# A change to a kernel

A Trainium2 kernel in Tile. Each change is traced through the code before it is run; then its result is given, and at the end why.

## The inputs

From the reference program:

~~~python
D_MODEL = 1024
BATCH = 1
SEQ = 512
DEPTH = 1
D_RNN = 1344
RNN_BLOCKS = 16
RNN_BLOCK_W = D_RNN // RNN_BLOCKS
RNN_CONV_W = 4
LRU_C = 8.0
N_HEADS = 16
N_KV = 4
HEAD_DIM = 64
GROUP = N_HEADS // N_KV
CMP_LEN = 32
CMP_STRIDE = 16
CMP_HIDDEN = 128
SEL_LEN = 64
N_SELECT = 16
WINDOW = 512
Q_BLOCK = 64
D_FF = 3 * D_MODEL
FFN_CONV_W = 3
EPS = 1e-6
NEG = -1e30
FORCE = 1e6
kernel_name = 'hybrid_rglru_nsa_convffn'
_drawn_inputs = setup_inputs
def setup_inputs(seed: int = 0) -> dict:
    key = jax.random.key(seed)
    k = jax.random.split(key, 28)
    def nrm(kk, shape, scale):
        return jax.random.normal(kk, shape, jnp.float32) * scale
    d, hd = D_MODEL, HEAD_DIM
    n_in = 2 * D_RNN + N_HEADS * hd + 6 * N_KV * hd + 3 * N_HEADS + 2 * d
    u = jax.random.uniform(k[9], (D_RNN,), jnp.float32, 0.9, 0.999)
    sg = u ** (1.0 / LRU_C)
    lam = jnp.log(sg) - jnp.log1p(-sg)
    return {
        'x': nrm(k[0], (BATCH, SEQ, d), 1.0),
        'norm1_g': 1.0 + nrm(k[1], (d,), 0.02),
        'w_in': nrm(k[2], (d, n_in), d ** -0.5),
        'rnn_conv_w': nrm(k[3], (RNN_CONV_W, D_RNN), RNN_CONV_W ** -0.5),
        'rnn_conv_b': nrm(k[4], (D_RNN,), 0.02),
        'rg_w_a': nrm(k[5], (RNN_BLOCKS, RNN_BLOCK_W, RNN_BLOCK_W), RNN_BLOCK_W ** -0.5),
        'rg_b_a': nrm(k[6], (D_RNN,), 0.02),
        'rg_w_x': nrm(k[7], (RNN_BLOCKS, RNN_BLOCK_W, RNN_BLOCK_W), RNN_BLOCK_W ** -0.5),
        'rg_b_x': nrm(k[8], (D_RNN,), 0.02),
        'lru_lambda': lam,
        'w_rnn_out': nrm(k[10], (D_RNN, d), D_RNN ** -0.5),
        'q_norm_g': 1.0 + nrm(k[11], (hd,), 0.02),
        'k_cmp_norm_g': 1.0 + nrm(k[12], (hd,), 0.02),
        'k_slc_norm_g': 1.0 + nrm(k[13], (hd,), 0.02),
        'k_win_norm_g': 1.0 + nrm(k[14], (hd,), 0.02),
        'cmp_pe_k': nrm(k[15], (CMP_LEN, hd), 0.1),
        'cmp_w1_k': nrm(k[16], (CMP_LEN * hd, CMP_HIDDEN), (CMP_LEN * hd) ** -0.5),
        'cmp_w2_k': nrm(k[17], (CMP_HIDDEN, hd), CMP_HIDDEN ** -0.5),
        'cmp_pe_v': nrm(k[18], (CMP_LEN, hd), 0.1),
        'cmp_w1_v': nrm(k[19], (CMP_LEN * hd, CMP_HIDDEN), (CMP_LEN * hd) ** -0.5),
        'cmp_w2_v': nrm(k[20], (CMP_HIDDEN, hd), CMP_HIDDEN ** -0.5),
        'w_attn_out': nrm(k[21], (N_HEADS * hd, d), (N_HEADS * hd) ** -0.5),
        'w_out': nrm(k[22], (d, d), d ** -0.5),
        'norm2_g': 1.0 + nrm(k[23], (d,), 0.02),
        'w_up': nrm(k[24], (d, 2 * D_FF), d ** -0.5),
        'ffn_conv_w': nrm(k[25], (FFN_CONV_W, 2 * D_FF), FFN_CONV_W ** -0.5),
        'ffn_conv_b': nrm(k[26], (2 * D_FF,), 0.02),
        'w_down': nrm(k[27], (D_FF, d), D_FF ** -0.5),
    }
def setup_inputs(seed=0):
    import zlib
    import numpy as np
    out = dict(_drawn_inputs(seed))
    spreads = {}
    factors = {'norm1_g': 6.662,
     'rg_b_a': 24.75,
     'rg_b_x': 8.0,
     'q_norm_g': 8.0,
     'k_cmp_norm_g': 50.155,
     'k_slc_norm_g': 8.0,
     'k_win_norm_g': 8.0,
     'cmp_pe_k': 8.0,
     'cmp_pe_v': 27.536,
     'norm2_g': 15.532,
     'ffn_conv_b': 15.375,
     'rnn_conv_b': 3.635}
    for name, (base, spread) in spreads.items():
        noise = np.random.default_rng([zlib.crc32(name.encode()), seed]).standard_normal(out[name].shape)
        drawn = base * np.exp(spread * noise) if base else spread * noise
        out[name] = jnp.asarray(drawn.astype(out[name].dtype))
    for name, factor in factors.items():
        out[name] = (out[name] * factor).astype(out[name].dtype)
    return out
~~~

## The kernel

This version passes the check below. Parts that the changes do not touch are left out, as marked.

~~~python
from contextlib import ExitStack, nullcontext
import numpy as np
import concourse.bass as bass
import concourse.tile as tile
from concourse import mybir
F32 = mybir.dt.float32
F32R = mybir.dt.float32r
I32 = mybir.dt.int32
AF = mybir.ActivationFunctionType
ALU = mybir.AluOpType
AX = mybir.AxisListType
PSUM = bass.MemoryType.PSUM
S = 512
D = 1024
D_RNN = 1344
D_FF = 3072
CH = 126
NCH = 11
NEG = -8e30
EPS = 1e-6
KO = D // 128
FC = D_FF // 128
# ... lines 23 to 26 left out
C_ID, C_ONE, C_MASK, C_CM, C_C01, C_BO, C_RM, C_HL = 0, 128, 256, 768, 896, 1024, 1026, 1030
NC_ = 1032
FILLS = [("q", 2), ("q", 3), ("qn", 1), ("k", 1), ("mga", 0), ("mga", 1), ("q", 4), ("q", 5), ("kf", 2), ("qn", 2),
         ("v", 1), ("mga", 2), ("q", 6), ("mga", 3), ("q", 7), ("qn", 3)]
# ... lines 31 to 42 stand in the diff
NPL = 6
DLAST = 2
SUM_AT, SUM_RATE = 20, ((43, 1.0), (66, 2.4), (82, 16.0), (116, 2.0), (999, 3.0))
WLEAD = 2
EARLY = "mmSSSmmSSmmm"
RNN_STEPS = ("rx0 rx1 rx2 rx3 rg0 rx4 rx5 rg1 scan0 rgate0 rgate1 rg2 rgate2 rgate3 rx6 gelu0 rx7 rgate4 rgate5 rg3 "
             "scan1 rx8 rx9 rgate6 rx10 rgate7 gelu1 rgate8 rg4 rg5 scan2 rgate9 gelu2")
# ... lines 50 to 55 stand in the diff
    p += [("w1v", 0, 1024), ("w1v", 1, 1024), ("q", 1, 1024), ("w2", 0, 192)]
    p += [("v0", 0, 912), ("v0", 1, 912), ("v0", 2, 608)]
    for k, c in FILLS:
        if k == "k":
            p += [("ks", c, 1024), ("kw", c, 1024)]
        elif k == "v":
            p += [("v1", 0, 1024), ("v1", 1, 1024)]
        elif k in ("q", "mga", "mgr"):
            p.append((k, c, 1024))
    p += [("ao", c, 1024) for c in range(8)]
# ... lines 66 to 77 stand in the diff
WIDX = {(n, c): i for i, (n, c, _) in enumerate(PLAN)}
def drain(g):
    while True:
        try:
# ... lines 82 to 86 left out
class Kern:
    def __init__(self, tc, nc, a, out):
        self.tc, self.nc, self.a, self.out = tc, nc, a, out
        self.wpos = 0
        self.wpri = 0
        self.pool_lo = False
# ... lines 93 to 99 stand in the diff
        raw = (rp or self.wp).tile([128, 1024], F32, name="wraw", bufs=1 if one else 2)
        hi = self.wp.tile([128, 1024], F32R, name="whi", bufs=3)
        lo = self.wp.tile([128, 1024], F32R, name="wlo", bufs=3)
        return raw, hi, lo
    def _wprep(self, i, rp=None, pri=None):
        nc = self.nc
        name, c, n = PLAN[i]
        more = self.rp2 if rp is None and i % 2 else None
        if name == "w2":
            raw = self.ea.tile([128, n], F32, name="w2r")
            hi, lo = (self.wp.tile([128, 1024], F32R, name=t, bufs=3) for t in ("whi", "wlo"))
        else:
# ... lines 112 to 118 stand in the diff
                 "u2": ((0, 512, s(0)), (512, 1024, s(1))),
                 "u3": ((0, 512, s(2)), (512, 1024, w[:, 512:1024]))}[name]
        else:
            q = ((0, n, w),)
        for o, e, src in q:
            dma = nc.sync.dma_start(raw[:, o:e], src)
        while self.sum_at <= i:
# ... lines 126 to 128 left out
        with self.tc.high_priority(self.wpri if pri is None else pri):
            self.last_hi = nc.scalar.copy(hi[:, :n], raw[:, :n])
            if self.pool_lo:
                for o in range(0, n, 256):
                    e = slice(o, min(o + 256, n))
                    nc.gpsimd.tensor_sub(lo[:, e], raw[:, e], hi[:, e].bitcast(F32))
            else:
                e = 512 if name == "rob" else n
                nc.vector.tensor_sub(lo[:, :e], raw[:, :e], hi[:, :e].bitcast(F32))
        if name == "rob":
            r = rows(NCH - 1)
            b = lambda x: x[:r, 512:].rearrange("p (m b c) -> p m b c", m=2, b=2)[:, :, 1]
            with self.tc.high_priority(HPRI):
                nc.vector.tensor_sub(b(hi), b(raw), b(hi).bitcast(F32))
        if name == "rg" and n == 1024:
            x = hi[:, 512:]
            with self.tc.high_priority(HPRI):
                nc.scalar.activation(x, x.bitcast(F32), AF.Copy, scale=self.cc[:, C_HL:C_HL + 1])
                nc.vector.scalar_tensor_tensor(x, lo[:, 512:].bitcast(F32), self.cc[:, C_HL + 1:C_HL + 2],
                                               x.bitcast(F32), ALU.mult, ALU.add)
        self.wready[(name, c)] = (hi, lo)
    def w(self, name, c, ahead=1):
        i = WIDX[(name, c)]
        while self.wpos <= min(i + ahead, len(PLAN) - 1):
            self._wprep(self.wpos)
            self.wpos += 1
        return self.wready.pop((name, c))
    def mm3(self, ps, wt, cols, rhs, first, last, rows=128):
        nc = self.nc
        wh, wl = (w[:rows, cols] for w in wt)
        xh, xl = (x[:rows] for x in rhs)
        nc.tensor.matmul(ps, wh, xh, start=first, stop=False)
        nc.tensor.matmul(ps, wh, xl, start=False, stop=False)
        nc.tensor.matmul(ps, wl, xh, start=False, stop=last)
    def proj_g(self, name, c):
        wt = self.w(name, c)
        ps = self.mmps()
        for k in range(KO):
            self.mm3(ps, wt, slice(128 * k, 128 * k + 128), (self.xh[:, k], self.xl[:, k]), k == 0, k == KO - 1)
            yield
        return ps
    def mmps(self):
        if self.early is None:
            return self.ps.tile([128, S], F32, name="mm", bufs=self.mmb)
        tag = EARLY[self.early]
        self.early += 1
        return self.ps.tile([128, S], F32, name="em", tag={"m": "mm", "S": "S"}[tag], bufs={"m": 2, "S": 3}[tag])
    def proj(self, name, c):
        return drain(self.proj_g(name, c))
    def split(self, hi, lo, src):
        self.nc.scalar.copy(hi, src)
        self.nc.vector.tensor_sub(lo, src, hi.bitcast(F32))
    def rsqrt(self, y, m, t):
        v = self.nc.vector
        v.tensor_scalar(y.bitcast(I32), m.bitcast(I32), -0.5, 1597463007.0, op0=ALU.mult, op1=ALU.add)
        v.tensor_mul(t, y, y)
        v.tensor_mul(t, t, m)
        v.scalar_tensor_tensor(t, t, -10.0 / 3, t, ALU.add, ALU.mult)
        v.scalar_tensor_tensor(y, t, 5.0, y, ALU.add, ALU.mult)
        v.tensor_mul(t, y, y)
        v.scalar_tensor_tensor(t, t, -0.5 * (3.0 / 8) ** 3, m, ALU.mult, ALU.mult)
        v.scalar_tensor_tensor(y, t, 1.5 * 3.0 / 8, y, ALU.add, ALU.mult)
    def norm_in(self, k, x, gcol):
        nc = self.nc
        g = self.pp[:, gcol + k:gcol + k + 1]
        nc.scalar.activation(self.xh[:, k], x, AF.Copy, scale=g)
        return nc.vector.scalar_tensor_tensor(self.xl[:, k], x, g, self.xh[:, k].bitcast(F32), ALU.mult, ALU.subtract)
    def norm_sq(self, k, x, pool):
# ... lines 197 to 200 left out
        else:
            sq = pool.tile([128, S], F32, name="sq", bufs=2)
            nc.scalar.activation(sq, x, AF.Square)
            nc.gpsimd.tensor_tensor(self.sqa, self.sqa, sq, ALU.add)
    def build(self):
        tc, nc, a = self.tc, self.nc, self.a
        tp = lambda name, **kw: tc.tile_pool(name=name, bufs=1, reuse_waits="tile", **kw)
        L = ExitStack()
        with L:
# ... lines 210 to 212 left out
            xp = self.xp = L.enter_context(tp("xp"))
            drp = self.drp = L.enter_context(tc.tile_pool(name="drp", bufs=1, space=bass.MemoryType.DRAM))
            self.mg = {}
            for n in ("mga", "mgr"):
                for c in range(8):
                    self.mg[n, c] = drp.tile([128, S], F32, name=f"{n}{c}")
# ... lines 219 to 225 left out
            self.xh = xp.tile([128, KO, S], F32R, name="xh")
            self.xl = xp.tile([128, KO, S], F32R, name="xl")
            R2 = ExitStack()
            with R2:
                with tp("at") as self.at, ExitStack() as at_ps, tc.manual_schedule(engines={mybir.EngineType.PE}):
                    self.ps = at_ps.enter_context(tp("psA", space=PSUM))
                    self.mmb = 2
# ... lines 233 to 239 left out
                    self.ot = otp.tile([128, KO, S], F32, name="ot")
# ... lines 241 to 250 left out
                self.ma = mgp.tile([128, KO, S], F32, name="ma")
                PB = ExitStack()
                self.ps = PB.enter_context(tp("psB", space=PSUM))
                self.mmb = 7
                with tp("xr") as self.xr:
                    self.attn_out()
            with tp("hgp", side="right") as self.hgp:
                self.hgh, self.hgl = {}, {}
                self.wpri = HPRI
                with tp("rnn") as self.rn:
# ... lines 261 to 268 stand in the diff
            with tp("ff") as self.ff, tc.manual_schedule(engines={mybir.EngineType.PE}):
                self.ffn()
            PB.close()
    def run(self, g):
        while True:
# ... lines 274 to 278 left out
    def norm1(self):
        nc, a, at = self.nc, self.a, self.ea
        self.queue = []
        self.gather = False
        self.ms_l = MS_L0
        x = at.tile([128, KO, S], F32, name="x")
# ... lines 285 to 287 left out
        wt = [self.wtiles(), self.wtiles()]
        n = 256
        c = [slice(n * j, n * j + n) for j in range(4)]
        for j in range(4):
            for i in range(2):
                nc.sync.dma_start(wt[i][0][:, c[j]], a["w"][i, :, c[j]])
# ... lines 294 to 298 left out
        for j in range(4):
            for i in range(2):
                k = 2 * j + i
                raw, hi, lo = wt[i]
                self.split(hi[:, c[j]], lo[:, c[j]], raw[:, c[j]])
                xl = self.norm_in(k, x[:, k], P_G1)
                if i == 1:
                    for kk in (k - 1, k):
                        for ps, w in zip(pss, wt):
                            self.mm3(ps, w[1:], slice(128 * kk, 128 * kk + 128), (self.xh[:, kk], self.xl[:, kk]),
                                     kk == 0, kk == KO - 1)
                if k == KO - 1:
# ... lines 311 to 314 left out
        for k in range(KO):
# ... lines 316 to 321 left out
            if k:
                with self.tc.issue_after(xl.ins):
                    nc.vector.tensor_tensor(sqa, sqa, sq, ALU.add)
        self.rstd2t = self.cst.tile([128, 4], F32, name="rstd2t")
        e = at.tile([128, 4, 128], F32, name="rse")
        def token_rstd():
            ms = msp[:, 0:8].rearrange("p (t c) -> p t c", t=4)
            for t in range(4):
                nc.tensor.matmul(ms[:, t], sqa[:, 128 * t:128 * t + 128], self.cc[:, C_ONE:C_ONE + 2],
# ... lines 331 to 333 left out
            with self.tc.high_priority(HPRI):
                nc.vector.tensor_scalar(m, ms[:, :, 0], 1.0 / D, EPS, op0=ALU.mult, op1=ALU.add)
                self.rsqrt(self.rstdt, m, w)
                nc.scalar.copy(e, self.rstdt.rearrange("p (t o) -> p t o", o=1).to_broadcast([128, 4, 128]))
            nc.vector.scalar_tensor_tensor(self.rstd2t, self.rstdt, 1.0 / 64, self.rstdt, ALU.mult, ALU.mult)
        def row_rstd():
# ... lines 340 to 342 left out
            with self.tc.high_priority(HPRI):
                nc.scalar.copy(self.rstd, pt)
        self.later(KO + MS1, token_rstd)
        self.later(KO + RT1, row_rstd)
        for c in range(2):
            pss.append(self.run(self.proj_g("vc", c)))
        return pss
    def before_heads(self, pss):
        nc, at = self.nc, self.at
        self.gkq = self.cst.tile([128, 3], F32, name="gkq")
        nc.vector.tensor_scalar(self.gkq, self.pp[:, P_KS:P_KS + 3], self.pp[:, P_QG:P_QG + 1], None, op0=ALU.mult)
# ... lines 354 to 373 left out
    def later(self, n, f, short=False):
        self.queue.append([n, f, short])
# ... lines 376 to 379 left out
    def due(self, n):
        while self.queue and self.queue[0][0] <= 0 and (n or not self.queue[0][2]):
# ... lines 382 to 385 left out
        return self.ps.tile(shape, F32, name="sp", tag=tag, bufs=n)
    def heads(self):
        fills = self.fills()
        self.ms_l = MS_L
        due = [0.0]
        def fill(n):
            due[0] += n
            while due[0] >= 1:
# ... lines 394 to 410 left out
        for h in range(16):
            nx = self.scores(h + 1) if h < 15 else iter(())
            at = self.attend(h, cur, mid)
            for step, ns in enumerate(STEPS):
# ... lines 415 to 420 left out
                for _ in range(ns):
                    next(nx, None)
                fill(FILL_RATE + FILL_MORE.get((h, step), 0))
            if h < 15:
                cur = drain(nx)
# ... lines 426 to 428 left out
    def fills(self):
        nc = self.nc
        for kind, c in FILLS:
            if kind == "q":
                yield from self.q_proj(c)
            elif kind == "qn":
                self.later(QN_L, lambda c=c: self.q_norm(c))
            elif kind == "k":
                yield from self.k_pair(c)
            elif kind == "kf":
                self.later(1, lambda c=c: self.k_fin(c, 0))
                self.later(4, lambda c=c: self.k_fin(c, 1))
            elif kind == "v":
                yield from self.v_pair(c)
            else:
                ps = yield from self.proj_g(kind, c)
                g = self.mgo.tile([128, S], F32, name="mgo", bufs=2)
                if kind == "mga":
                    nc.scalar.copy(g, ps)
# ... lines 448 to 451 left out
        nc, at = self.nc, self.ea
# ... lines 453 to 469 left out
        nc, at = self.nc, self.ea
        ch = getattr(self, "ch" + kind)
        ps = self.mmps()[:, 0:272].rearrange("p (s g i) -> p s g i", s=2, g=4)
# ... lines 473 to 500 left out
    def compress_out(self):
        nc, at, keep = self.nc, self.ea, self.at
        w2h, w2l = self.w("w2", 0)
        hk, (hv, hvl) = self.hk, self.hv
        ps = self.mmps()[:, 0:256].rearrange("p (g d) -> p g d", g=4)
# ... lines 506 to 514 left out
        ps = self.mmps()[:, 0:128]
# ... lines 516 to 523 left out
        def rest():
            ms = self.ps.tile([128, 128], F32, name="T", bufs=2)
            nc.tensor.matmul(ms, self.cc[:, C_ONE:C_ONE + 128], k2, start=True, stop=True)
            nc.vector.tensor_scalar(k2, ms, 1.0 / 128, EPS, op0=ALU.mult, op1=ALU.add)
            self.rsqrt(y, k2, t)
            nc.vector.scalar_tensor_tensor(kc, kc, self.gkq[:, 2:3], y, ALU.mult, ALU.mult)
            kv = kc.rearrange("p (g i) -> p g i", g=4)
            self.split(self.kcs[:, :, 0], self.kcs[:, :, 1], kv)
        self.later(2, rest)
    def head_ms(self, ps, dst):
        nc, at = self.nc, self.at
# ... lines 535 to 537 left out
        def rest():
            ms = self.short_ps([128, 4, 2])
            for t in range(4):
                nc.tensor.matmul(ms[:, t], sq[:, 128 * t:128 * t + 128], self.cc[:, C_BO:C_BO + 2], start=True, stop=True)
            nc.vector.tensor_copy(dst, ms)
        self.later(self.ms_l, rest, True)
    def head_rms(self, dst, msb, n, post):
        nc, at = self.nc, self.at
# ... lines 546 to 553 left out
        nc, at = self.nc, self.at
# ... lines 555 to 583 left out
        nc, at = self.nc, self.at
# ... lines 585 to 596 left out
        nc, at = self.nc, self.at
        ps = yield from self.proj_g("q", c)
# ... lines 599 to 613 left out
        nc, at = self.nc, self.at
# ... lines 615 to 646 left out
        nc, at = self.nc, self.at
# ... lines 648 to 650 left out
            ps = self.ps.tile([128, n], F32, name="mm", bufs=self.mmb)
# ... lines 652 to 661 left out
    def cmp_scores(self, g):
        nc, at = self.nc, self.at
        s = self.hd.tile([128, 4, 4, 32], F32, name="cs", bufs=1)
        lo = self.hd.tile([128, 4, 4, 32], F32, name="cl", bufs=1)
        for r2 in range(2):
            ps = self.ps.tile([128, 2, 4, 64], F32, name="S", bufs=3)
# ... lines 668 to 697 left out
    def cmp_probs(self, g):
        nc, at = self.nc, self.at
        p = self.cp
        T = self.ps.tile([128, S], F32, name="T", bufs=2)
# ... lines 702 to 715 left out
        nc, at = self.nc, self.at
# ... lines 717 to 729 left out
            ps = self.ps.tile([128, len(xs), n], F32, name="S", bufs=3)
# ... lines 731 to 749 left out
    def attend(self, h, s, mid):
        nc, at = self.nc, self.at
# ... lines 752 to 761 left out
        for bank in ([(0, 0)], [(0, 1), (0, 3)], [(1, 1), (1, 3)], [(1, 0)], [(0, 2), (1, 2)]):
            T = self.ps.tile([128, S], F32, name="T", bufs=2)
# ... lines 764 to 791 left out
        o = slice(64 * (h % 2), 64 * (h % 2) + 64)
        t = at.tile([128, S], F32, name="olo", tag="scr", bufs=2)
        nc.scalar.copy(t[0:64], O[64:128])
        nc.vector.tensor_tensor(self.ot[o, h // 2], O[0:64], t[0:64], ALU.add)
    def out_split(self, otl):
        self.oh = otl.tile([128, KO, S], F32R, name="oh")
        self.ol = otl.tile([128, KO, S], F32R, name="ol")
        for k in range(KO):
            self.split(self.oh[:, k], self.ol[:, k], self.ot[:, k])
    def renorm(self, k):
        nc = self.nc
        x = self.xr.tile([128, S], F32, name="xr", bufs=2)
# ... lines 804 to 806 left out
    def attn_out(self):
        nc, oh, ol = self.nc, self.oh, self.ol
        self.last_tab = self.last_exp
        for k in range(KO):
            nc.sync.dma_start(self.ma[:, k], self.mg["mga", k])
            nc.vector.tensor_mul(self.ma[:, k], self.ma[:, k], self.rstd)
            self.tab(self.ma[:, k], self.ma[:, k], AF.Sigmoid)
        for m in range(8):
            wt = self.w("ao", m)
            ps = self.ps.tile([128, S], F32, name="mm", bufs=self.mmb)
            for k in range(KO):
                self.mm3(ps, wt, slice(128 * k, 128 * k + 128), (oh[:, k], ol[:, k]), k == 0, k == KO - 1)
# ... lines 819 to 821 left out
            ins = nc.vector.tensor_mul(self.ma[:, m], ps, self.ma[:, m]).ins
            if m == 3:
                with self.tc.issue_after(ins):
                    self.c8 = self.lru_c8()
                    self.npw = self.cst.tile([128, 3 * FC + 8], F32, name="npw")
                    for j in range(3):
                        o = P_FW + (2 * j + 1) * FC
                        nc.vector.tensor_scalar(self.npw[:, j * FC:j * FC + FC], self.pp[:, o:o + FC], -1.0, None,
                                                op0=ALU.mult)
# ... lines 831 to 833 left out
    def lru_exp(self):
# ... lines 835 to 837 left out
        self.nc.vector.tensor_scalar(self.lt, lam, -1.0, None, op0=ALU.mult)
        self.nc.vector.tensor_tensor(self.lt, self.lt, lam, ALU.max)
        self.tab(self.ly, self.lt, AF.Exp, scale=-1.0)
    def lru_c8(self):
# ... lines 842 to 847 left out
        v.tensor_scalar(t, y, 2.0, None, op0=ALU.add)
# ... lines 849 to 851 left out
        v.tensor_scalar(y, t, 2.0 / 19, 2.0 / 17, op0=ALU.mult, op1=ALU.add)
        for n in range(15, 0, -2):
            v.tensor_mul(y, y, t)
            v.tensor_scalar(y, y, 2.0 / n, None, op0=ALU.add)
# ... lines 856 to 858 left out
        v.tensor_scalar(c8, t, 8.0, None, op0=ALU.mult)
        return c8
    def rnn(self):
# ... lines 862 to 866 left out
        def rx(c):
# ... lines 868 to 870 left out
            nc.scalar.copy(u[:, 3:], ps)
# ... lines 872 to 875 left out
            for j in range(3):
                nc.vector.scalar_tensor_tensor(xc, u[:, j:j + S], pc(P_CW, j * NCH + c), xc, ALU.mult, ALU.add)
            xch = rn.tile([128, S], F32R, name="xch", bufs=5)
            xcl = rn.tile([128, S], F32R, name="xcl", bufs=5)
            self.split(xch, xcl, xc)
            if (c ^ 1) < NCH:
                st[c ^ 1] = rn.tile([128, S], F32R, name="st", bufs=4)
                i = slice(0, 42) if c % 2 else slice(84, 126)
# ... lines 884 to 886 left out
        def gates(t, xs):
            wt = self.w("rg", t)
# ... lines 889 to 891 left out
            for o in range(n)[::-1]:
                for gi in range(2):
                    pss[o, gi] = self.ps.tile([128, S], F32, name="mm", bufs=self.mmb)
                    b = gi * n + o
                    self.mm3(pss[o, gi], wt, slice(128 * b, 128 * b + 128), xs[o][1:], True, n == 1, rows(2 * t + o))
            for o in range(n)[::-1]:
                c = 2 * t + o
                if n == 2:
                    for gi in range(2):
                        b = gi * n + o
                        nc.tensor.matmul(pss[o, gi], wt[0][0:126, 512 + 128 * b:640 + 128 * b], st[c][0:126],
# ... lines 903 to 908 left out
                res.append((c, r, iv))
            return res
        def scan(batch):
            av = {}
            for c, r, iv in batch:
# ... lines 914 to 918 left out
                nc.vector.scalar_tensor_tensor(r, tm, 1.0, r, ALU.add, ALU.mult)
            for c, r, iv in batch:
                self.tab(r, r, AF.Sqrt, scale=-1.0)
                nc.vector.tensor_mul(iv, iv, r)
                nc.vector.tensor_tensor_scan(iv, av[c], iv, 0.0, ALU.mult, ALU.add)
                hc[c] = iv
        def rgate(c):
            ps = self.proj("rgate", c)
            gs[c] = self.hgp.tile([128, S], F32, name="g", tag=f"l{c}")
            if c < 8:
                self.last_g = nc.scalar.copy(gs[c], ps)
            else:
                with self.tc.high_priority(HPRI):
# ... lines 932 to 934 left out
        def gelu(cs):
            for c in cs:
# ... lines 937 to 942 left out
                self.split(self.hgh[c][:n], self.hgl[c][:n], hg[:n])
                if c == NCH - 1:
                    self.hgb = self.hgp.tile([128, S], F32R, name="hgb")
                    nc.scalar.copy(self.hgb[:n], hg[:n])
# ... lines 947 to 949 left out
        for step in RNN_STEPS:
# ... lines 951 to 953 left out
            elif kind == "rg":
                hs[n] = gates(n, [xs[c] for c in range(2 * n, min(2 * n + 2, NCH))])
            elif kind == "scan":
                scan(sum((hs[t] for t in range(2 * n, 2 * n + 2)), []))
            elif kind == "rgate":
                rgate(n)
            else:
                gelu(range(4 * n, min(4 * n + 4, NCH)))
# ... lines 962 to 973 stand in the diff
            part(m, w, range(8))
        for step in MERGE:
            kind, m = step[:-1], int(step[-1])
            if kind == "roa":
                early(m)
            elif kind == "rob":
                wh, wl = self.w("rob", m)
            elif kind == "a":
                o = 256 * (m % 2)
                part(m, (wh[:, o:], wl[:, o:]), range(8, NCH - 1))
            else:
                for b, x in enumerate((self.hgh[NCH - 1], self.hgb)):
# ... lines 986 to 1010 stand in the diff
            nc.tensor.matmul(ms[:, t], self.sqa[:, 128 * t:128 * t + 128], self.cc[:, C_ONE:C_ONE + 2],
                             start=True, stop=True)
        small = lambda n: mr.tile([128, 4], F32, name=n)
        m, y, w = small("rsm"), small("rsy"), small("rsw")
        e = mr.tile([128, 4, 128], F32, name="rse")
        with self.tc.high_priority(HPRI):
            nc.vector.tensor_scalar(m, ms[:, :, 0], 1.0 / D, EPS, op0=ALU.mult, op1=ALU.add)
            self.rsqrt(y, m, w)
            nc.scalar.copy(e, y.rearrange("p (t o) -> p t o", o=1).to_broadcast([128, 4, 128]))
        ps.append(self.proj("up", FC))
        with self.tc.high_priority(HPRI):
            pt = self.ps.tile([128, S], F32, name="mm", bufs=self.mmb)
            for t in range(4):
                nc.tensor.transpose(pt[:, 128 * t:128 * t + 128], e[:, t], self.ident)
# ... lines 1025 to 1030 stand in the diff
        def first(j, h):
            if h == 0:
                self.ws[j] = self.drp.tile([128, 2048], F32, name=f"ws{j}")
            o = slice(64 * h, 64 * h + 64)
# ... lines 1035 to 1041 stand in the diff
                    first(js[n], h)
                    yield
            if 0 <= n - 1 < len(js):
                add(js[n - 1], slice(0, 64), a["wa"][js[n - 1]])
            if 0 <= n - 2 < len(js):
# ... lines 1047 to 1053 stand in the diff
        pc = lambda base, c: self.pp[:, base + c:base + c + 1]
        nu = 2 * FC
        f = [ff.tile([128, 8, S], F32, name="f0")]
        fs = lambda j: f[j // 8][:, j % 8]
        npw = self.npw
        def conv(src, c, neg=False):
            tap = lambda j: npw[:, j * FC + c - FC:j * FC + c - FC + 1] if neg else pc(P_FW, j * nu + c)
            y = ff.tile([128, S], F32, name="y", bufs=4)
            nc.scalar.activation(y, src, AF.Identity, bias=pc(P_FB, c), scale=tap(2))
            for j in (1, 0):
                n = 2 - j
                nc.vector.scalar_tensor_tensor(y[:, n:], src[:, 0:S - n], tap(j), y[:, n:], ALU.mult, ALU.add)
            return y
        def plain(c):
            ps = self.up0.pop(0) if self.up0 else self.proj("up", c)
            nc.vector.tensor_mul(ps, ps, self.rstd)
# ... lines 1070 to 1076 stand in the diff
            self.split(*SB[name], src)
        def prep(x, tmp):
            for k in range(KO):
                nc.vector.scalar_tensor_tensor(x[:, k], self.xn[:, k], pc(P_G2, k), self.rstd, ALU.mult, ALU.mult)
                if k % 4 == 3:
                    yield
            lo, hi = slice(0, 256), slice(256, 512)
            b11, b12, b21, b22 = x[:, 0:4, lo], x[:, 0:4, hi], x[:, 4:8, lo], x[:, 4:8, hi]
            t = lambda: tmp.tile([128, 4, 256], F32, name="t", bufs=3)
            op("b11", b11)
            t1 = t()
            nc.vector.tensor_sub(t1, b11, b12)
            yield
            op("t1", t1)
            t2 = t()
            nc.vector.scalar_tensor_tensor(t2, t1, -1.0, b22, ALU.mult, ALU.subtract)
            yield
            op("t2", t2)
            t3 = t()
            nc.vector.tensor_sub(t3, b22, b12)
            yield
            op("t3", t3)
            op("b22", b22)
            yield
            op("b21", b21)
            t4 = t()
            nc.vector.scalar_tensor_tensor(t4, t2, -1.0, b21, ALU.mult, ALU.subtract)
# ... lines 1104 to 1141 stand in the diff
        with self.tc.tile_pool(name="xt", bufs=1, reuse_waits="tile") as xt:
            x = xt.tile([128, KO, S], F32, name="xs")
            steps = prep(x, xt)
            for j in range(NPL):
# ... lines 1146 to 1148 left out
                gated(j, yg, plain(FC + j))
                next(steps, None)
            for _ in steps:
                pass
        f += [self.xp.tile([128, 8, S], F32, name="f" + t, tag=t) for t in ("xh", "xl")]
# ... lines 1154 to 1162 stand in the diff
    def down(self, fd, fs):
        nc = self.nc
        ps = [self.ps.tile([128, S], F32, name="mm", bufs=self.mmb) for _ in range(7)]
        ps.append(self.ps.tile([128, S], F32, name="misc"))
        ops = {}
        def get(k):
            w = self.w("dn", k, 2 if k < 2 else 1)
            h, l = (fd.tile([128, S], F32R, name=n, bufs=4) for n in ("fh", "fl"))
            nc.scalar.copy(h, fs(k))
            with self.tc.issue_after(self.last_sum.ins):
                nc.vector.tensor_sub(l, fs(k), h.bitcast(F32))
            ops[k] = (w, (h, l))
        def mm(m, k):
            w, x = ops[k]
            self.mm3(ps[m], w, slice(128 * m, 128 * m + 128), x, k == 0, k == FC - 1)
        get(0)
        get(1)
        for ms in (range(0, 4), range(4, 8)):
            for k in range(2):
                for m in ms:
                    mm(m, k)
        for k in range(2, FC - DLAST):
            get(k)
            for m in range(8):
                mm(m, k)
        for k in range(FC - DLAST, FC):
            get(k)
        for m in range(8):
            for k in range(FC - DLAST, FC):
                mm(m, k)
            o = self.ff.tile([128, S], F32, name="y", bufs=4)
            nc.vector.tensor_add(o, ps[m], self.xn[:, m])
            nc.sync.dma_start(self.out[:, m], o)
def lay_out(i):
    f = np.float32
    w_in = np.asarray(i["w_in"])
    sizes = [D_RNN, D_RNN, 1024] + [256] * 6 + [48, 1024, 1024]
    names = ["rx", "rgate", "q", "kc", "vc", "ks", "vs", "kw", "vw", "ng", "mgr", "mga"]
    wi, o = {}, 0
    for n, s in zip(names, sizes):
        wi[n] = w_in[:, o:o + s]
        o += s
    def kmaj(w):
        return w.reshape(-1, 128, w.shape[1]).transpose(1, 0, 2)
    chans = [slice(CH * c, min(CH * c + CH, D_RNN)) for c in range(NCH)]
    ro = np.zeros((128, NCH, 1024), f)
    for c, s in enumerate(chans):
        ro[:s.stop - s.start, c] = i["w_rnn_out"][s]
    def gate_block(w, co, ci):
        z = np.zeros((128, 128), f)
        for n in range(16):
            a0, a1 = max(84 * n, chans[ci].start), min(84 * n + 84, chans[ci].stop)
            b0, b1 = max(84 * n, chans[co].start), min(84 * n + 84, chans[co].stop)
            if a0 < a1 and b0 < b1:
                z[a0 - chans[ci].start:a1 - chans[ci].start, b0 - chans[co].start:b1 - chans[co].start] = \
                    w[n, a0 - 84 * n:a1 - 84 * n, b0 - 84 * n:b1 - 84 * n]
# ... lines 1219 to 1224 stand in the diff
            w = wi[n][:, chans[c]]
            if n == "rx":
                more = wi["rgate"][:, 1260:1304] if c == NCH - 1 else wi["rgate"][:, 1304 + 2 * c:1306 + 2 * c]
            else:
                more = wi["rgate"][:, 1324 + 2 * c:1326 + 2 * c]
            b = kmaj(np.concatenate([w, more], 1))
        elif n in ("q", "kc", "vc", "ks", "kw", "mgr", "mga"):
            b = kmaj(wi[n][:, 128 * c:128 * c + 128])
        elif n == "v0":
            v = np.concatenate([wi["vs"][:, :128], wi["vw"][:, :128], wi["ng"]], 1)
            b = kmaj(v)[:, 3 * c:3 * c + 3]
        elif n == "v1":
            v = np.concatenate([wi["vs"][:, 128:], wi["vw"][:, 128:]], 1)
            b = kmaj(v)[:, 4 * c:4 * c + 4]
        elif n in ("w1k", "w1v"):
            b = kmaj(np.asarray(i["cmp_w1_" + n[2]]))[:, 8 * c:8 * c + 8]
        elif n == "w2":
            w2k, w2v = np.asarray(i["cmp_w2_k"]), np.asarray(i["cmp_w2_v"])
            b = np.concatenate([w2k, w2k, w2v], 1)
        elif n == "ao":
            b = kmaj(np.asarray(i["w_attn_out"])[:, 128 * c:128 * c + 128])
        elif n == "rg":
            cs = range(2 * c, min(2 * c + 2, NCH))
            b = [gate_block(np.asarray(i[w]), co, co) for w in ("rg_w_a", "rg_w_x") for co in cs]
            if len(cs) == 2:
                for w in ("rg_w_a", "rg_w_x"):
                    for co in cs:
                        z = gate_block(np.asarray(i[w]), co, co ^ 1)
                        k = slice(84, 126) if co % 2 else slice(0, 42)
# ... lines 1254 to 1286 stand in the diff
    pp[:, P_G1:P_G1 + 8] = np.asarray(i["norm1_g"]).reshape(8, 128).T
    pp[:, P_G2:P_G2 + 8] = np.asarray(i["norm2_g"]).reshape(8, 128).T
    for col, n in ((P_KS, "k_slc_norm_g"), (P_KW, "k_win_norm_g"), (P_KC, "k_cmp_norm_g"), (P_QG, "q_norm_g")):
        pp[:, col] = np.tile(np.asarray(i[n]), 2)
    for c, s in enumerate(chans):
# ... lines 1292 to 1298 left out
    nu = 2 * FC
    for j in range(3):
        pp[:, P_FW + j * nu:P_FW + (j + 1) * nu] = np.asarray(i["ffn_conv_w"])[j].reshape(nu, 128).T
    pp[:, P_FB:P_FB + nu] = np.asarray(i["ffn_conv_b"]).reshape(nu, 128).T
    cc = np.zeros((128, NC_), f)
# ... lines 1304 to 1310 left out
    cc[:, C_CM:C_CM + 128] = np.where(ok, 0.0, NEG).reshape(128, 128)
    cc[:, C_C01:C_C01 + 128] = ok.reshape(128, 128)
# ... lines 1313 to 1317 left out
    def pe_pad(pe):
        p = np.asarray(pe).reshape(2, 8, 2, 64).transpose(2, 3, 1, 0).reshape(128, 1, 8, 2)
        z = np.zeros((128, 4, 8, 3), f)
        z[..., :2] = p
# ... lines 1322 to 1328 stand in the diff
    from concourse.bass_utils import run_bass_kernel_spmd
    nc = bacc.Bacc("TRN2", target_bir_lowering=False, num_devices=1)
    arrays = lay_out(inputs)
    aps = {k: nc.dram_tensor("in_" + k, v.shape, mybir.dt.from_np(v.dtype), kind="ExternalInput").ap()
           for k, v in arrays.items()}
    out = nc.dram_tensor("out_0", (128, KO, S), F32, kind="ExternalOutput").ap()
# ... lines 1335 to 1337 left out
    y = np.asarray(r.results[0]["out_0"])
    return np.ascontiguousarray(y.transpose(1, 0, 2).reshape(D, S).T)[None]
~~~

## The check

Each version is built for the chip and then run in the instruction-level simulator with its race detector on. The run must end, and the outputs must be finite and agree with the reference within bounds. A version can fail by a data race, a semaphore race, a deadlock, NaN or inf, wrong values, a read of memory that it has not written, or a refusal by the build. The simulator fills memory that was never written with NaN and refuses most reads of bytes that still belong to an earlier tile. Tile gives a tile its slot at its first write; tiles of one tag take their slots in the order in which the code first writes them, while other ready work may be reordered; a deadlock over slots is found when the kernel is built.

## Change 1, to the kernel above

~~~diff
--- before.py
+++ after.py
@@ -31,12 +31,12 @@
 FILLS += [("mga", 4), ("kf", 3)] + [("mga", c) for c in range(5, 8)] + [("mgr", c) for c in range(8)]
 FILL_RATE = 1.8
 PRO = 5
-FILL_MORE = {(0, 0): 2, (0, 1): 1.5, (1, 5): 0.8, (4, 0): 0.8, (4, 1): 1.5, (4, 2): 1.2, (4, 3): 0.5, (7, 3): 1, (8, 0): 2, (12, 1): 2}
+FILL_MORE = {(0, 0): 2, (0, 1): 1.5, (1, 5): 0.8, (4, 0): 0.8, (4, 1): 1.5, (4, 2): 1.2, (4, 3): 0.5, (7, 3): 1, (8, 0): 2, (12, 1): 2, (14, 5): 1, (15, 0): 1}
 FILL_CP = 1.2
 LAG = 2
 STEPS = (1, 1, 2, 2, 0, 0)
 CMP_AT, CSTEP = 3, 4
-MS_L0, MS_L, KL1, KL2, QN_L = 4, 3, 12, 14, 6
+MS_L0, MS_L, KL1, KL2, QN_L = 4, 3, 14, 16, 6
 MS1, RT1, SQ_W = 2, 8, 4
 VP0 = 4
 HPRI = 200
@@ -50,6 +50,7 @@
 RNN_STEPS = [(s.rstrip("0123456789"), int(s.lstrip("abcdefghijklmnopqrstuvwxyz"))) for s in RNN_STEPS.split()]
 MERGE = ("roa0 roa1 roa2 rob0 a0 a1 roa3 b0 b1 roa4 rob1 a2 b2 roa5 a3 b3 roa6 rob2 a4 b4 a5 b5 roa7 rob3 "
          "a6 b6 a7 b7").split()
+MP = [4 * (m % 2) + m // 2 for m in range(8)]
 def weight_plan():
     p = [("kc", 0, 1024), ("kc", 1, 1024), ("vc", 0, 1024), ("vc", 1, 1024)]
     p += [("ks", 0, 1024), ("kw", 0, 1024), ("w1k", 0, 1024), ("w1k", 1, 1024), ("q", 0, 1024)]
@@ -66,12 +67,15 @@
     p += [(k, c, 256 if (k, c) == ("rg", 5) else 1024) for k, c in RNN_STEPS if k not in ("scan", "gelu")]
     for step in MERGE:
         p += [(step[:3], int(step[3:]), 1024)] if step[:2] == "ro" else []
-    p += [("wo", c, 1024) for c in range(8)]
+    def pairs(a, b):
+        q = [("u1", a, 1024), ("u2", a, 1024)]
+        for j in range(a, b):
+            q += [("u1", j + 1, 1024), ("u2", j + 1, 1024)] * (j + 1 < b) + [("u3", j, 1024), ("u4", j, 512)]
+        return q
+    p += pairs(FC, FC + 4)
     for j in range(NPL):
         p += [("up", j, 1024), ("up", FC + j, 1024)]
-    p += [("u1", NPL, 1024), ("u2", NPL, 1024)]
-    for j in range(NPL, FC):
-        p += [("u1", j + 1, 1024), ("u2", j + 1, 1024)] * (j + 1 < FC) + [("u3", j, 1024), ("u4", j, 512)]
+    p += pairs(NPL, FC)
     p += [("dn", c, 1024) for c in range(24)]
     return p
 PLAN = weight_plan()
@@ -93,7 +97,7 @@
         self.wready = {}
         self.sum_steps = self.sums()
         self.sum_at = SUM_AT
-        self.sum_done = NPL - 1
+        self.sum_done = set()
         self.rp2 = None
     def wtiles(self, rp=None, one=True):
         one = one and rp is not None
@@ -112,7 +116,7 @@
             raw, hi, lo = self.wtiles(rp or more, more is None)
         w = self.a["w"][i, :, :n]
         if name in ("u1", "u2", "u3"):
-            while self.sum_done < c:
+            while c not in self.sum_done:
                 next(self.sum_steps)
             s = lambda n: self.ws[c][32 * n:32 * n + 32].rearrange("r (p x) -> (r p) x", p=4)
             q = {"u1": ((0, 512, w[:, 0:512]), (512, 1024, s(3))),
@@ -261,8 +265,6 @@
                     self.rnn()
                 self.wpri = 0
                 with tp("mrg") as self.mr:
-                    self.mh = self.mr.tile([128, KO, S], F32R, name="mh")
-                    self.ml = self.mr.tile([128, KO, S], F32R, name="ml")
                     self.merge()
                     self.xn = mgp.tile([128, KO, S], F32, name="xn", tag="ma")
                     self.w_out()
@@ -962,12 +964,44 @@
     def merge(self):
         nc, mr = self.nc, self.mr
         sg, ps = {}, {}
+        mr.tile([128, 8], F32, name="mpad")
+        SB = self.SB = {}
+        for n, (t, h) in enumerate([(t, h) for t in ("b11", "t1", "t2", "t3", "b22", "b21", "t4") for h in "hl"]):
+            if n < 6:
+                if n % 3 == 0:
+                    tag = "xh" if n == 0 else "xl"
+                    room = self.xp.tile([128, KO * S], F32R, name="m" + tag, tag=tag)
+                o = 8 + 1024 * (n % 3)
+                x = room[:, o:o + 1024].rearrange("p (k t) -> p k t", k=4)
+            else:
+                x = mr.tile([128, 4, 256], F32R, name="m" + t + h)
+            SB.setdefault(t, []).append(x)
+        def op(name, k, src):
+            h, l = SB[name]
+            self.split(h[:, k], l[:, k], src)
+        def prep(k, x1, x2):
+            lo, hi = slice(0, 256), slice(256, 512)
+            v = nc.vector
+            if x2 is None:
+                op("b11", k, x1[:, lo])
+                v.tensor_sub(x1[:, lo], x1[:, lo], x1[:, hi])
+                op("t1", k, x1[:, lo])
+                return
+            t2 = mr.tile([128, 256], F32, name="mt", bufs=2)
+            v.scalar_tensor_tensor(t2, x1[:, lo], -1.0, x2[:, hi], ALU.mult, ALU.subtract)
+            op("t2", k, t2)
+            v.tensor_sub(x1[:, hi], x2[:, hi], x1[:, hi])
+            op("t3", k, x1[:, hi])
+            op("b22", k, x2[:, hi])
+            op("b21", k, x2[:, lo])
+            v.scalar_tensor_tensor(t2, t2, -1.0, x2[:, lo], ALU.mult, ALU.subtract)
+            op("t4", k, t2)
         def part(m, w, cs):
             for i, c in enumerate(cs):
                 self.mm3(ps[m], w, slice(128 * i, 128 * i + 128), (self.hgh[c], self.hgl[c]), c == 0, False, CH)
         def early(m):
             sg[m] = mr.tile([128, S], F32, name="sg", bufs=5)
-            nc.sync.dma_start(sg[m], self.mg["mgr", m])
+            nc.sync.dma_start(sg[m], self.mg["mgr", MP[m]])
             w = self.w("roa", m)
             self.tab(sg[m], sg[m], AF.Sigmoid)
             ps[m] = self.ps.tile([128, S], F32, name="mm", bufs=self.mmb)
@@ -986,25 +1020,29 @@
                     i = 512 + 256 * (m % 2) + 128 * b
                     nc.tensor.matmul(ps[m], wh[:CH, i:i + 128], x[:CH], start=False, stop=(b == 1))
                 nc.vector.tensor_mul(sg[m], ps[m], sg[m])
-                nc.vector.tensor_add(sg[m], sg[m], self.ma[:, m])
-                self.split(self.mh[:, m], self.ml[:, m], sg[m])
+                nc.vector.tensor_add(sg[m], sg[m], self.ma[:, MP[m]])
+                prep(m // 2, sg[m - m % 2], sg[m] if m % 2 else None)
     def w_out(self):
         nc, mr = self.nc, self.mr
-        for m in range(8):
-            wt = self.w("wo", m)
-            ps = self.ps.tile([128, S], F32, name="mm", bufs=self.mmb)
-            for k in range(KO):
-                self.mm3(ps, wt, slice(128 * k, 128 * k + 128), (self.mh[:, k], self.ml[:, k]), k == 0, k == KO - 1)
-            xr = mr.tile([128, S], F32, name="xr", bufs=2)
-            nc.sync.dma_start(xr, self.a["x"][:, m])
-            nc.vector.tensor_add(self.xn[:, m], ps, xr)
+        man = self.tc.manual_schedule(engines={mybir.EngineType.PE})
+        man.__enter__()
+        def rest(j, r0, r1):
+            self.rest(j, r0, r1)
+            for m, r, f in ((2 * (j - FC), r0, nc.vector.tensor_add), (2 * (j - FC) + 1, r1, nc.vector.tensor_sub)):
+                xr = mr.tile([128, S], F32, name="xr", bufs=2)
+                nc.sync.dma_start(xr, self.a["x"][:, m])
+                f(self.xn[:, m], xr, r)
+        with self.tc.tile_pool(name="sd", bufs=1, reuse_waits="tile") as self.sd:
+            part = self.seed(FC, 3)
+            for j in range(FC, FC + 4):
+                nx = self.seed(j + 1) if j + 1 < FC + 4 else None
+                rest(j, *part)
+                part = nx
         for m in range(8):
             self.norm_in(m, self.xn[:, m], P_G2)
         for m in range(8):
             self.norm_sq(m, self.xn[:, m], mr)
         self.wpri = HPRI
-        man = self.tc.manual_schedule(engines={mybir.EngineType.PE})
-        man.__enter__()
         ps = [self.proj("up", 0)]
         ms = self.ps.tile([128, S], F32, name="misc")[:, 0:8].rearrange("p (t c) -> p t c", t=4)
         for t in range(4):
@@ -1025,6 +1063,47 @@
             nc.scalar.copy(self.rstd, pt)
         man.__exit__(None, None, None)
         self.up0 = ps
+    def prod(self, ps, w, o, name, start=False, ks=range(4)):
+        nc = self.nc
+        for k in ks:
+            c = slice(o + 128 * k, o + 128 * k + 128)
+            xh, xl = (x[:, k] for x in self.SB[name])
+            nc.tensor.matmul(ps, w[0][:, c], xh, start=start and k == 0, stop=False, skip_group_check=True)
+            nc.tensor.matmul(ps, w[0][:, c], xl, start=False, stop=False, skip_group_check=True)
+            nc.tensor.matmul(ps, w[1][:, c], xh, start=False, stop=(k == 3), skip_group_check=True)
+    def seed(self, j, late=4):
+        nc = self.nc
+        r0 = self.ps.tile([128, S], F32, name="mm", bufs=self.mmb)
+        r1 = self.ps.tile([128, S], F32, name="mm", bufs=self.mmb)
+        a, d, c, e = r0[:, 0:256], r0[:, 256:512], r1[:, 0:256], r1[:, 256:512]
+        w = self.w("u1", j, WLEAD)
+        self.prod(a, w, 0, "b11", True)
+        if late == 4:
+            self.prod(c, w, 512, "t2", True)
+            w = self.w("u2", j, WLEAD)
+            self.prod(d, w, 512, "t1")
+            self.prod(e, w, 0, "t3")
+        else:
+            w2 = self.w("u2", j)
+            self.prod(d, w2, 512, "t1")
+            for ks in (range(late), range(late, 4)):
+                self.prod(c, w, 512, "t2", True, ks)
+                self.prod(e, w2, 0, "t3", False, ks)
+        with self.tc.high_priority(HPRI):
+            ad = self.sd.tile([128, S], F32, name="ad", bufs=2)
+            ac = self.sd.tile([128, 256], F32, name="ac", bufs=2)
+            nc.scalar.copy(ad, r0)
+            nc.vector.tensor_tensor(ac, c, ad[:, 0:256], ALU.add)
+            nc.vector.tensor_tensor(d, d, ac, ALU.add)
+            nc.vector.tensor_tensor(c, e, ac, ALU.add)
+            self.last_sum = nc.vector.tensor_tensor(e, c, ad[:, 256:512], ALU.add)
+        return r0, r1
+    def rest(self, j, r0, r1):
+        w = self.w("u3", j, WLEAD)
+        self.prod(r0[:, 256:512], w, 0, "b22")
+        self.prod(r0[:, 0:256], w, 512, "b21")
+        w = self.w("u4", j, WLEAD)
+        self.prod(r1[:, 0:256], w, 0, "t4")
     def sums(self):
         nc, a = self.nc, self.a
         self.ws = {}
@@ -1035,7 +1114,7 @@
             nc.sync.dma_start(self.ws[j][o], a["wi"][j, o])
         def add(j, o, src):
             nc.gpsimd.dma_start(self.ws[j][o], src, accum_op=ALU.add, max_dma_last_dim=8192)
-        js = list(range(NPL, FC))
+        js = [*range(FC, FC + 4), *range(NPL, FC)]
         for n in range(len(js) + 3):
             for h in range(2):
                 if n < len(js):
@@ -1047,7 +1126,7 @@
                 add(js[n - 2], slice(96, 128), self.ws[js[n - 2]][32:64])
             if 0 <= n - 3 < len(js):
                 add(js[n - 3], slice(64, 96), self.ws[js[n - 3]][96:128])
-                self.sum_done = js[n - 3]
+                self.sum_done.add(js[n - 3])
             yield
     def ffn(self):
         nc, ff = self.nc, self.ff
@@ -1070,7 +1149,8 @@
             return conv(ps, c)
         def gated(j, yg, yv):
             nc.gpsimd.tensor_mul(fs(j), yg, yv)
-        SB = {}
+        SB = self.SB = {}
+        self.sd = ff
         ff.tile([128, 8], F32, name="opad")
         def op(name, src):
             SB[name] = [ff.tile([128, 4, 256], F32R, name=name + h) for h in ("h", "l")]
@@ -1104,38 +1184,8 @@
             yield
             op("t4", t4)
             yield
-        def prod(ps, w, o, name, start=False):
-            for k in range(4):
-                c = slice(o + 128 * k, o + 128 * k + 128)
-                xh, xl = (x[:, k] for x in SB[name])
-                nc.tensor.matmul(ps, w[0][:, c], xh, start=start and k == 0, stop=False, skip_group_check=True)
-                nc.tensor.matmul(ps, w[0][:, c], xl, start=False, stop=False, skip_group_check=True)
-                nc.tensor.matmul(ps, w[1][:, c], xh, start=False, stop=(k == 3), skip_group_check=True)
-        def seed(j):
-            r0 = self.ps.tile([128, S], F32, name="mm", bufs=self.mmb)
-            r1 = self.ps.tile([128, S], F32, name="mm", bufs=self.mmb)
-            a, d, c, e = r0[:, 0:256], r0[:, 256:512], r1[:, 0:256], r1[:, 256:512]
-            w = self.w("u1", j, WLEAD)
-            prod(a, w, 0, "b11", True)
-            prod(c, w, 512, "t2", True)
-            w = self.w("u2", j, WLEAD)
-            prod(d, w, 512, "t1")
-            prod(e, w, 0, "t3")
-            with self.tc.high_priority(HPRI):
-                ad = ff.tile([128, S], F32, name="ad", bufs=2)
-                ac = ff.tile([128, 256], F32, name="ac", bufs=2)
-                nc.scalar.copy(ad, r0)
-                nc.vector.tensor_tensor(ac, c, ad[:, 0:256], ALU.add)
-                nc.vector.tensor_tensor(d, d, ac, ALU.add)
-                nc.vector.tensor_tensor(c, e, ac, ALU.add)
-                self.last_sum = nc.vector.tensor_tensor(e, c, ad[:, 256:512], ALU.add)
-            return r0, r1
         def rest(j, r0, r1):
-            w = self.w("u3", j, WLEAD)
-            prod(r0[:, 256:512], w, 0, "b22")
-            prod(r0[:, 0:256], w, 512, "b21")
-            w = self.w("u4", j, WLEAD)
-            prod(r1[:, 0:256], w, 0, "t4")
+            self.rest(j, r0, r1)
             yg = conv(r0, j)
             nc.scalar.activation(yg, yg, AF.Gelu_apprx_tanh)
             gated(j, yg, conv(r1, FC + j, True))
@@ -1154,9 +1204,9 @@
         ff.tile([128, 56], F32, name="fpad")
         with self.tc.tile_pool(name="fd", bufs=1, reuse_waits="tile") as fd:
             self.rp2 = fd
-            part = seed(NPL)
+            part = self.seed(NPL)
             for j in range(NPL, FC):
-                nx = seed(j + 1) if j + 1 < FC else None
+                nx = self.seed(j + 1) if j + 1 < FC else None
                 rest(j, *part)
                 part = nx
             self.down(fd, fs)
@@ -1219,6 +1269,11 @@
         return z
     def up(c):
         return kmaj(np.asarray(i["w_up"])[:, 128 * c:128 * c + 128])
+    def rows2(j):
+        if j < FC:
+            return up(j), up(FC + j)
+        o = 256 * (j - FC)
+        return [kmaj(np.asarray(i["w_out"])[:, x:x + 128]) for x in (o, o + 128)]
     W = np.zeros((len(PLAN), 128, 1024), f)
     for t, (n, c, cols) in enumerate(PLAN):
         if n in ("rx", "rgate"):
@@ -1254,33 +1309,32 @@
                         b.append(np.concatenate([z[k], z[k], z[k], np.zeros((2, 128), f)]))
             b = np.stack(b, 1)
         elif n == "roa":
-            b = ro[:, :8, 128 * c:128 * c + 128]
+            b = ro[:, :8, 128 * MP[c]:128 * MP[c] + 128]
         elif n == "rob":
-            b = [ro[:, k, 128 * m:128 * m + 128] for m in (2 * c, 2 * c + 1) for k in (8, 9)]
-            for m in (2 * c, 2 * c + 1):
+            ms = MP[2 * c:2 * c + 2]
+            b = [ro[:, k, 128 * m:128 * m + 128] for m in ms for k in (8, 9)]
+            for m in ms:
                 r = ro[:84, 10, 128 * m:128 * m + 128]
                 z = np.zeros((2, 128), f)
                 b += [np.concatenate([r, r[h:h + 42], z]) for h in (0, 42)]
             b = np.stack(b, 1)
-        elif n == "wo":
-            b = kmaj(np.asarray(i["w_out"])[:, 128 * c:128 * c + 128])
         elif n == "up":
             b = up(c)
         elif n == "u1":
-            b = np.concatenate([up(c)[:, 0:4], np.zeros((128, 4, 128), f)], 1)
+            b = np.concatenate([rows2(c)[0][:, 0:4], np.zeros((128, 4, 128), f)], 1)
         elif n == "u2":
             continue
         elif n == "u3":
-            b = np.concatenate([np.zeros((128, 4, 128), f), up(c)[:, 4:8]], 1)
+            b = np.concatenate([np.zeros((128, 4, 128), f), rows2(c)[0][:, 4:8]], 1)
         elif n == "u4":
-            b = up(FC + c)[:, 4:8]
+            b = rows2(c)[1][:, 4:8]
         else:
             b = np.asarray(i["w_down"])[128 * c:128 * c + 128]
         W[t, :, :cols] = b.reshape(128, cols)
-    w0 = np.zeros((FC, 4, 128, 4, 128), f)
-    wa = np.zeros((FC, 2, 128, 4, 128), f)
-    for j in range(NPL, FC):
-        g, v = up(j), up(FC + j)
+    w0 = np.zeros((FC + 4, 4, 128, 4, 128), f)
+    wa = np.zeros((FC + 4, 2, 128, 4, 128), f)
+    for j in range(NPL, FC + 4):
+        g, v = rows2(j)
         w0[j] = np.stack([g[:, 0:4], v[:, 0:4], g[:, 4:8], g[:, 0:4]])
         wa[j] = np.stack([v[:, 0:4], v[:, 4:8]])
     pp = np.zeros((128, NP_), f)
@@ -1322,7 +1376,7 @@
         return z
     x = np.asarray(i["x"])[0].T.reshape(8, 128, S).transpose(1, 0, 2)
     arrays = {"w": W, "pp": pp, "cc": cc, "pek": pe_pad(i["cmp_pe_k"]), "pev": pe_pad(i["cmp_pe_v"]),
-              "x": x, "wi": w0.reshape(FC, 128, 2048), "wa": wa.reshape(FC, 64, 2048)}
+              "x": x, "wi": w0.reshape(FC + 4, 128, 2048), "wa": wa.reshape(FC + 4, 64, 2048)}
     return {k: np.ascontiguousarray(v) for k, v in arrays.items()}
 def kernel(**inputs):
     import concourse.bacc as bacc
~~~

### Trace

1. The hunks in order.
 - `FILL_MORE`, `KL1`, `KL2`: attention fill pacing only.
 - `MP`: a row-block permutation.
 - `weight_plan`: eight "wo" blocks become `pairs(FC, FC + 4)`; the FFN part becomes `pairs(NPL, FC)`.
 - `sum_done`: an integer becomes a set.
 - Driver: tiles `mh` and `ml` in `mrg` go.
 - `merge`: `SB` operands, six in rooms of `xp` tags "xh" and "xl", eight in `mr`; new `op` and `prep`; reads of `mg` and `ma` use `MP`.
 - `w_out`: seven-product form through `seed` and `rest`, pool `sd`, PE manual scheduling entered earlier.
 - `prod`, `seed`, `rest`: become methods.
 - `sums`: `js` gains 24 to 27.
 - `ffn`: uses the methods.
 - `lay_out`: `rows2`, permuted `roa`/`rob`, larger `wi` and `wa`.

2. Pacing. The new `FILL_MORE` entries and lags move when deferred work is issued. The lines that consume `KL1` and `KL2` are left out, so nothing is concluded there.

3. `MP`. m = 0..7 gives 0, 4, 1, 5, 2, 6, 3, 7. `roa` takes columns `128 * MP[c]`, `rob` takes `MP[2 * c:2 * c + 2]`, the gate is `self.mg["mgr", MP[m]]` and the addend is `self.ma[:, MP[m]]`. For m = 3: block 5 in all four. Even m gives block m//2, odd m gives 4 + m//2, so the pair handed to `prep` is (k, 4 + k). Consistent.

4. The plan. It yields u1 24, u2 24, u1 25, u2 25, u3 24, u4 24, u1 26, and so on, ending u3 27, u4 27. PE use order is seed 24, seed 25, rest 24, seed 26, matching. First trip: `self.w("u1", 24, 2)` prepares three blocks against `bufs=3`; `self.w("u2", 24)` with ahead 1 reaches u1 25, already prepared. Seed 25's `self.w("u1", 25, 2)` reaches u3 24, whose slot is that of u1 24, which seed 24 has finished reading. This closes by the PE order.

5. Sums. Does a block read `self.ws[c]` before its adds? `while c not in self.sum_done: next(self.sum_steps)` runs until `self.sum_done.add(js[n - 3])`, which follows the third add. For c = 24, js[0], this is n = 3. For c = 6, js[4], n = 7; the last, 23, is js[21], n = 24, and the loop runs `len(js) + 3` = 25 trips, 0 to 24. `wi` and `wa` have 28 rows, enough for index 27. `rows2(27)` takes `w_out` columns 768 and 896. Closed.

6. The algebra in `prep`. Even m: b11 = x1 low, then x1 low becomes b11 - b12 = t1. Odd m: t2 = -t1 - b22, x1 high becomes b22 - b12 = t3, b22, b21, t4 = -t2 - b21. These are the FFN's own forms. In `w_out` the second result is subtracted from `xr`, as `conv(r1, FC + j, True)` negates it in the FFN. For sg lifetimes with five slots: at `roa5` the live ones are 2, 3, 4, 5, because b1 finished with 0 and 1. No shortage.

7. PSUM flags in `seed(FC, 3)`. Product a starts with k = 0 in r0 and d follows with `start=False`. In r1, c starts at k = 0 and e follows in the same bank without start. The second pass has ks = (3), so `start and k == 0` is false and nothing is cleared twice. This is the idiom of the Trainium skill's PSUM page: `first_mm` only on the first matmul in the bank, with disjoint columns. Live mm tiles: four of seven at most in the loop.

8. Rooms. n = 0, 1, 2 (b11 h, b11 l, t1 h) lie in the "xh" room, n = 3, 4, 5 (t1 l, t2 h, t2 l) in the "xl" room. Offsets are 8, 1032, 2056; the last end is 3080 of 4096, in bounds. The eight `mr` tiles are 4096 bytes each, 32768 in all, equal to the removed `mh` plus `ml`. `mpad` and `mt` add about 2 KiB and `sd` adds 6 KiB; the total cannot be formed from the printed lines.

9. Who else owns those tags? `self.xh = xp.tile([128, KO, S], F32R, name="xh")` and `self.xl` likewise, in `xp`, opened by `tp("xp")`, with `bufs=1`. The new line is `room = self.xp.tile([128, KO * S], F32R, name="m" + tag, tag=tag)`. That the default tag is the name agrees with `f += [self.xp.tile(..., tag=t) for t in ("xh", "xl")]`. So `mxh` and `xh` share one slot, and likewise the xl pair.
 Question: are the old tiles dead by the time `merge` first writes `mxh`?
 Their reads by rnn projections are earlier. But after the products, `w_out` keeps `self.norm_in(m, self.xn[:, m], P_G2)`, whose body is `nc.scalar.activation(self.xh[:, k], x, AF.Copy, scale=g)` and a vector write to `self.xl[:, k]`. Then `self.proj("up", 0)` reads `self.xh[:, k]` through `proj_g`.

10. Is `self.xh` rebound between the two? The driver lines between `rnn` and `w_out` are printed in full: only `wpri`, the pool `mrg`, `merge`, and `xn`. `merge` binds `room` and `SB`, not `self.xh`. `w_out` goes from the `sd` block straight to the `norm_in` loop. Parts of `rnn` are left out, but no printed line there rebinds it; the old code served both norms with one tile. The names therefore still mean the original tiles.

11. Consequence by hand. A tile's release depends on all of its accessors, so `xh` is released only after the `norm_in` writes, the up projections of `w_out` and the FFN's `plain` projections. First `mxh` write: m = 0, step `b0`, `op("b11", 0, ...)`, whose `split` writes room columns from 8. With one slot in the tag it must wait for that release. The `norm_in` write needs `self.xn[:, m]`, which needs `rest(24, r0, r1)`, which needs `seed(24)`, which reads `SB["b11"]` in `mxh`. The chain is: `mxh` write waits on `xh` release, on `norm_in`, on `xn`, on the product, on the `mxh` write. That closes into a cycle. The same holds for `mxl` through t1 l and t2.
 By contrast `xn` with `tag="ma"` is sound, since `self.ma` has no access after `merge`, and the FFN's f tiles of these tags come after the last use of `self.xh`.

12. Can reordering escape? Not along this chain: every link is a data dependence or the single slot, and priorities alter neither. Were the slot instead handed over early, the later accesses to `self.xh` would touch a slot already given to `mxh`, a stale-tile fault, but release by all accessors makes the cycle come first.

13. Remaining places. `self.sd = ff` sets the pool for FFN seeds before the seeds; `SB = self.SB = {}` gives the FFN its own operands. `tensor_tensor(ac, c, ad[:, 0:256])` has one PSUM input, and so do the other sums. `f(self.xn[:, m], xr, r)` likewise has one. These are legal.

14. Weighing. The algebra, flags, plan and sums close. The shared slot of `xh`/`mxh` is a certain cycle on every schedule, met while the kernel is built, before any values exist. The forecast is a deadlock over slots; the residual doubt is a rebinding in lines of `rnn` that are left out.

Verdict before the run: it deadlocks (chance of passing: 9 in 100).

### Result

The version deadlocked.

~~~text
DeadlockException: Deadlock detected!
Tile sg_6327 (needed by I-6328, InstDMACopy from kernel.py::1004) is waiting for a slot of tag 'sg' (without tag= or offset=, a tile's tag is its name) of pool 'mrg' (bufs=5); all of that tag's slots are held by sg_6088, sg_6122, sg_6156, sg_6209, sg_6270.
Tile mxh_6078 (needed by I-6247, InstTensorCopy from kernel.py::183) is waiting for a slot of tag 'xh' of pool 'xp' (bufs=1); all of that tag's slots are held by xh_92.
Tile xr_6893 (needed by I-6894, InstDMACopy from kernel.py::1033) is waiting for a slot of tag 'xr' (without tag= or offset=, a tile's tag is its name) of pool 'mrg' (bufs=2); all of that tag's slots are held by xr_6762, xr_6765.
Tile whi_6635 (needed by I-6639, InstTensorCopy from kernel.py::134) is waiting for a slot of tag 'whi' (without tag= or offset=, a tile's tag is its name) of pool 'wp' (bufs=3); all of that tag's slots are held by whi_6506, whi_6561, whi_6568.
Tile wraw_6674 (needed by I-6677, InstDMACopy from kernel.py::128) is waiting for a slot of tag 'wraw' (without tag= or offset=, a tile's tag is its name) of pool 'wp' (bufs=2); all of that tag's slots are held by wraw_6634, wraw_6641.
If the tiles on a line above must be live at the same time, raise bufs= for their tag or give some of them another tag.
  line 1389, in kernel: with tile.TileContext(nc) as tc:
~~~

## Trying a fix

Step 11 found this fault. The message's `mxh_6078`, needed by I-6247, waits for tag 'xh' of pool 'xp' (bufs=1), held by `xh_92`, which `norm_in` in `w_out` still uses. The repair gives the second norm fresh `xh` and `xl` tiles after the products.

~~~diff
--- before.py
+++ after.py
@@ -1039,4 +1039,6 @@
                 rest(j, *part)
                 part = nx
+        self.xh = self.xp.tile([128, KO, S], F32R, name="xh")
+        self.xl = self.xp.tile([128, KO, S], F32R, name="xl")
         for m in range(8):
             self.norm_in(m, self.xn[:, m], P_G2)
~~~

The first `xh` and `xl` now end with the projections before `merge`, the rooms end with the last `seed` and `rest`, and the second pair ends with `plain`, before the `f` tiles. Each tag therefore has one owner at a time, in code order. The new tiles match the slot's size, so no space is added. The risk is a second fault hidden by the deadlock, such as the left-out pacing lines or numerical error; the printed algebra and slot counts close. Chance of passing: 85 in 100.

The patched version passed the check.

The run confirms that the cycle is gone and that no second fault shows; the patched version was not run on a chip. The patch cures the fault and keeps the change. "the rooms end with the last `seed` and `rest`" is false of `rest`: it reads `b22`, `b21` and `t4`, which lie in `mr`. Given up is overlap: `norm_in` of early blocks waits for seed 27's reads. Rooms outside these tags would need space nobody has summed.

## Why change 1 failed

A tile is released only after all its accessors, and a tag with one slot cannot pass to a new tile before that. Before change 1 nothing else took the slots of these two tags until the `f` tiles, allocated after the last use of the names, so one pair of tiles could serve both norms.

On a chip. The build stops while the instructions are being ordered, so no program exists and nothing reaches a chip.

The trace in hindsight. The forecast was right. Steps 9 to 11 decided it.

Step 4 is false twice. "whose slot is that of u1 24": with three slots the order u1 24, u2 24, u1 25, u2 25, u3 24 gives u2 25 the slot of u1 24 and u3 24 that of u2 24; both are read in seed 24, so its conclusion stands. "prepares three blocks": `self.w("rob", 3)` with ahead 1 already prepared u1 24, so that call prepares two.

Steps 2 and 10 met left-out lines. The holder `xh_92` fits step 10: no new tile replaced it. The patched version, which adds no space, settles the unsummed space of step 8.

To carry over. When a change places a new tile under an existing tag with one slot, list every later access through the old Python name. If a later access to the old tile depends on the new tile's contents, the slot cannot pass on unless that name is bound to a fresh tile before that access.
